# A change to a kernel

A Trainium2 kernel in raw Bass. Each change is traced through the code before it is run; then its result is given, and at the end why.

## The inputs

From the reference program:

~~~python
D_MODEL = 1024
BATCH = 1
SEQ = 256
DEPTH = 1
N_META = 16
N_HEADS = 16
N_KV_HEADS = 4
HEAD_DIM = 64
Q_PER_KV = N_HEADS // N_KV_HEADS
Q_DIM = N_HEADS * HEAD_DIM
KV_DIM = N_KV_HEADS * HEAD_DIM
WINDOW = 128
ATT_BLOCK = 128
N_BUCKETS = 32
MAX_DISTANCE = 128
SSM_EXPAND = 2
D_INNER = SSM_EXPAND * D_MODEL
SSM_HEAD_DIM = 64
N_SSM_HEADS = D_INNER // SSM_HEAD_DIM
N_GROUPS = 4
HEADS_PER_GROUP = N_SSM_HEADS // N_GROUPS
D_STATE = 128
CONV_WIDTH = 4
CONV_DIM = D_INNER + 2 * N_GROUPS * D_STATE
CHUNK = 128
DT_MIN = 0.001
DT_MAX = 0.1
N_EXPERTS = 32
TOP_K = 4
D_FF = D_MODEL
SWIGLU_ALPHA = 1.702
SWIGLU_LIMIT = 7.0
MOE_BLOCK = 256
N_BRANCHES = 2
EPS = 1e-5
IN_SIZES = (Q_DIM, KV_DIM, KV_DIM, D_INNER, CONV_DIM, N_SSM_HEADS, N_BRANCHES * D_MODEL)
IN_DIM = sum(IN_SIZES)
kernel_name = "hybrid_swa_ssd_moe_block"
_drawn_inputs = setup_inputs
def setup_inputs(seed: int = 0) -> dict:
    key = jax.random.key(seed)
    ks = jax.random.split(key, 24)
    def nrm(k, shape, scale):
        return jax.random.normal(k, shape, jnp.float32) * scale
    def gain(k, shape):
        return 1.0 + nrm(k, shape, 0.02)
    dt0 = jnp.exp(jax.random.uniform(ks[8], (DEPTH, N_SSM_HEADS), jnp.float32)
                  * (math.log(DT_MAX) - math.log(DT_MIN)) + math.log(DT_MIN))
    return {
        "x": nrm(ks[0], (BATCH, SEQ, D_MODEL), 1.0),
        "meta_tokens": nrm(ks[1], (N_META, D_MODEL), 1.0),
        "rel_bias": nrm(ks[2], (N_BUCKETS, N_HEADS), 0.5),
        "norm_mix_g": gain(ks[3], (DEPTH, D_MODEL)),
        "w_in": nrm(ks[4], (DEPTH, D_MODEL, IN_DIM), D_MODEL ** -0.5),
        "attn_sinks": nrm(ks[5], (DEPTH, N_HEADS), 0.5),
        "conv_w": nrm(ks[6], (DEPTH, CONV_WIDTH, CONV_DIM), CONV_WIDTH ** -0.5),
        "conv_b": nrm(ks[7], (DEPTH, CONV_DIM), 0.01),
        "dt_bias": dt0 + jnp.log(-jnp.expm1(-dt0)),
        "a_log": jnp.log(jax.random.uniform(ks[9], (DEPTH, N_SSM_HEADS), jnp.float32, 1.0, 16.0)),
        "d_skip": gain(ks[10], (DEPTH, N_SSM_HEADS)),
        "ssm_norm_g": gain(ks[11], (DEPTH, D_INNER)),
        "w_attn_br": nrm(ks[12], (DEPTH, Q_DIM, D_MODEL), Q_DIM ** -0.5),
        "w_ssm_br": nrm(ks[13], (DEPTH, D_INNER, D_MODEL), D_INNER ** -0.5),
        "w_out": nrm(ks[14], (DEPTH, D_MODEL, D_MODEL), D_MODEL ** -0.5),
        "norm_ffn_g": gain(ks[15], (DEPTH, D_MODEL)),
        "w_router": nrm(ks[16], (DEPTH, D_MODEL, N_EXPERTS), D_MODEL ** -0.5),
        "b_router": nrm(ks[17], (DEPTH, N_EXPERTS), 0.01),
        "w_exp_in": nrm(ks[18], (DEPTH, N_EXPERTS, D_MODEL, 2 * D_FF), D_MODEL ** -0.5),
        "b_exp_in": nrm(ks[19], (DEPTH, N_EXPERTS, 2 * D_FF), 0.01),
        "w_exp_out": nrm(ks[20], (DEPTH, N_EXPERTS, D_FF, D_MODEL), D_FF ** -0.5),
        "b_exp_out": nrm(ks[21], (DEPTH, N_EXPERTS, D_MODEL), 0.01),
        "norm_final_g": gain(ks[22], (D_MODEL,)),
    }
def setup_inputs(seed=0):
    import zlib
    import numpy as np
    out = dict(_drawn_inputs(seed))
    spreads = {}
    factors = {'attn_sinks': 8.0, 'b_exp_in': 8.0, 'b_exp_out': 8.0, 'norm_final_g': 2.83}
    for name, (base, spread) in spreads.items():
        noise = np.random.default_rng([zlib.crc32(name.encode()), seed]).standard_normal(out[name].shape)
        drawn = base * np.exp(spread * noise) if base else spread * noise
        out[name] = jnp.asarray(drawn.astype(out[name].dtype))
    for name, factor in factors.items():
        out[name] = (out[name] * factor).astype(out[name].dtype)
    return out
~~~

## The kernel

This version passes the check below. Parts that the changes do not touch are left out, as marked.

~~~python
import math
from contextlib import ExitStack
import numpy as np
import concourse.bass as bass
from concourse import mybir
F32 = mybir.dt.float32
BF16 = mybir.dt.bfloat16
U32 = mybir.dt.uint32
I32 = mybir.dt.int32
ALU = mybir.AluOpType
ACT = mybir.ActivationFunctionType
AX = mybir.AxisListType.X
P = 128
D = 1024
KT = D // P
META = 16
SEQ = 256
NT = META + SEQ
BLK = 128
HEADS, KV, HD = 16, 4, 64
NB, MAXD, WINDOW = 32, 128, 128
DI = 2048
SH = 32
# ... lines 24 to 27 left out
E = 32
FF = 1024
CAP = 64
PASSES = SEQ // CAP
EPS = 1e-5
# ... lines 33 to 39 left out
SLOTS = 12
SLOT = 2048
FSLOTS = 7
PARTS = 6
BUF = 2 * SLOT
NEG = -1e30
VL = 400
LK = NT + META + BLK
def distance_one_hots():
# ... lines 49 to 56 left out
    oh = np.zeros((NB + 1, 2, VL), np.float32)
# ... lines 58 to 61 left out
    def __init__(self, eng, sem, base=0):
        self.eng, self.sem, self.base, self.n = eng, sem, base, 0
    def link(self, ins):
        self.n += 1
        ins.then_inc(self.sem, 1)
        self.eng.wait_ge(self.sem, self.base + self.n)
def hybrid_layer(nc, x, meta, rel, g_mix, w_in, sinks, conv_w, conv_b, dt_bias, a_log, d_skip, g_ssm,
                 w_att, w_ssm, w_out, g_ffn, w_rt, b_rt, w1, b1, w2, b2, g_fin, c_sq, c_oh, out):
    ctx = ExitStack()
    with ctx:
        def sb(name, shape, dt=F32):
            return ctx.enter_context(nc.sbuf_tensor(name, shape, dt))
        def sem(name):
            return ctx.enter_context(nc.semaphore(name))
        ring = sb("ring", [P, SLOTS, SLOT])
        squares = sb("squares", [P, 5, P])
        ident, tri_le, tri_gt, ones, iota2 = (squares[:, i, :] for i in range(5))
        wdt = sb("wdt", [P, KT, SH])
        wrt = sb("wrt", [P, KT, E])
        rows = sb("rows", [P, 2, P])
        cols = sb("cols", [P, 152])
        col_cw, col_cb = cols[:, 0:96], cols[:, 96:120]
        col_gmix, col_gffn, col_gssm = cols[:, 120:128], cols[:, 128:136], cols[:, 136:152]
        dtb, alog, dskip, brt = (sb(n, [P, 32]) for n in ("dtb", "alog", "dskip", "brt"))
        sink_nat, sink_p = sb("sink_nat", [P, HEADS]), sb("sink_p", [P, HEADS])
        half_neg = sb("half_neg", [P, 8])
        ssq, rstd = sb("ssq", [P, 8]), sb("rstd", [P, 8])
        dts = sb("dts", [P, 7, 96])
# ... lines 90 to 93 left out
        arena = sb("arena", [P, 25408])
        def at(off, *shape, dt=F32):
            n = int(np.prod(shape))
            words = n if dt != BF16 else n // 2
            v = arena[:, off:off + words]
            if dt != F32:
                v = v.bitcast(dt)
            if len(shape) == 1:
                return v
            names = "abcd"[:len(shape)]
            return v.rearrange(f"p ({' '.join(names)}) -> p {' '.join(names)}",
                               **{names[i]: shape[i] for i in range(len(shape))})
# ... lines 106 to 110 left out
        R = 11520
# ... lines 112 to 137 left out
        sq_scratch = at(R + 12544, 512)
        yT = at(S0, 16, SEQ)
        mT = at(0, KT, SEQ)
# ... lines 141 to 158 stand in the diff
        SM = R + 13312
        gsel = at(SM, 2, CAP, dt=BF16)
        bsel = at(SM + 64, CAP, dt=BF16)
        pos = at(SM + 96, 2, 40)
        wtok = at(SM + 176, 2, 40)
        ident3 = at(SM + 256, 40)
        ofl = at(SM + 296, 8)
# ... lines 166 to 177 stand in the diff
        bias_rows = nc.dram_tensor("bias_rows", (HEADS, 2, VL), F32, kind="Internal").ap()
        slot_loaded = [sem(f"slot_loaded{i}") for i in range(SLOTS)]
        slot_used = sem("slot_used")
        even_loaded = [sem(f"even_loaded{i}") for i in range(PARTS)]
        odd_loaded = [sem(f"odd_loaded{i}") for i in DOUBLED]
        x_in, const_in, vec_in, row_in, rel_in = (sem(n) for n in ("x_in", "const_in", "vec_in", "row_in", "rel_in"))
        toep_out, toep_in, xres_in, b1_in, b1_spread, b2_in, gfin_in, out_done = (sem(n) for n in (
            "toep_out", "toep_in", "xres_in", "b1_in", "b1_spread", "b2_in", "gfin_in", "out_done"))
        dve_chain, act_chain = sem("dve_chain"), sem("act_chain")
        zeros_set, sq_done, ssq_ready, rstd_ready, un_ready, acc_final, tail_chain = (sem(n) for n in (
            "zeros_set", "sq_done", "ssq_ready", "rstd_ready", "un_ready", "acc_final", "tail_chain"))
        tile_ready, tile_saved = sem("tile_ready"), sem("tile_saved")
        rows_T, cols_saved, tab_ready, avec_ready, avec_saved = (sem(n) for n in (
            "rows_T", "cols_saved", "tab_ready", "avec_ready", "avec_saved"))
        a_ready, cum_ready, decay_ready, alog_exp, nabs_ready, dt_exp = (sem(n) for n in (
            "a_ready", "cum_ready", "decay_ready", "alog_exp", "nabs_ready", "dt_exp"))
        qk_ready, logit_done, max_ready, exp_ready, p_ready, pt_ready, ptm_saved, ptb_saved, pv_ready, ya_saved = (
            sem(n) for n in ("qk_ready", "logit_done", "max_ready", "exp_ready", "p_ready", "pt_ready",
                             "ptm_saved", "ptb_saved", "pv_ready", "ya_saved"))
        conv_ready, csig_ready, xs_ready, tr_ready, tr_saved, xdec0_ready, st0_ready, st0_saved, z_ready, z_saved = (
            sem(n) for n in ("conv_ready", "csig_ready", "xs_ready", "tr_ready", "tr_saved", "xdec0_ready",
                             "st0_ready", "st0_saved", "z_ready", "z_saved"))
        au_ready, seg_ready, e_ready, m_ready, y_ready, y_done, yn_ready = (sem(n) for n in (
# ... lines 201 to 209 stand in the diff
                             "esig_ready", "hs_ready", "hT_ready", "hT_saved"))
        b_ready, gw_ready, ye_saved, last_sc_ready, fin_ready = (sem(n) for n in (
            "b_ready", "gw_ready", "ye_saved", "last_sc_ready", "fin_ready"))
        def cols_of(w, c0, kt=KT, k0=0, n=256):
            return w[k0 * P:(k0 + kt) * P, c0:c0 + n].rearrange("(k p) c -> p k c", p=P)
        def slot_view(s, *shape):
            names = "abc"[:len(shape)]
            return ring[:, s, 0:int(np.prod(shape))].rearrange(
                f"p ({' '.join(names)}) -> p {' '.join(names)}", **{names[i]: shape[i] for i in range(len(shape))})
        chunks = []
        def add(*parts):
# ... lines 221 to 226 left out
        for j in range(2):
            for r in range(0, 4, 2):
                parts = []
# ... lines 230 to 241 left out
        def att_branch_chunk(dp):
            parts = []
# ... lines 244 to 247 left out
            return add(*parts)
        ca = [att_branch_chunk(dp) for dp in range(2)]
        cs = []
        for dp in range(4):
            if dp >= 2:
                ca.append(att_branch_chunk(dp))
# ... lines 254 to 265 stand in the diff
        T_X = 23
        T_Y = T_X + 24
        T_END = T_Y + 16
# ... lines 269 to 274 left out
        released = [None] * FRONT
        released[ck], released[cvv] = (tile_ready, T_K + 2), (tile_ready, T_V + 3)
        for i, n in enumerate(cq):
            released[n] = (tile_ready, T_Q[2 * i + 1] + 1)
        for i, n in enumerate(cx):
            released[n] = (tile_ready, T_X + 2 * i + 2)
        for i, pair in enumerate(cz):
            for n in pair:
                released[n] = (z_ready, 2 * i + 2)
        for dp in range(4):
            for n in cg[dp]:
# ... lines 286 to 293 stand in the diff
            return bank[4 if it else 7]
        GATE_FIRST = 5
        gate_before = [int(t in (1, 4, 6)) for t in range(8)]
# ... lines 297 to 302 left out
        def expert_arrived(eng, i, t, pair, odd):
            _, loaded = expert_buf(i, odd)
            eng.wait_ge(loaded, (pair if i in DOUBLED else t) * 16 + 16)
        w1_v = w1.rearrange("e (s p k) c -> e s p (k c)", p=P, k=2)
        w2_v = w2.rearrange("e (h p r) n -> e h p (r n)", p=P, r=4)
        def expert_sources(e, ahead=0):
            one = bass.ds(e, 1)
            src = [w1_v[ahead:][one, s].rearrange("e p f -> p (e f)") for s in range(4)]
            src += [w2_v[ahead:][one, h].rearrange("e p f -> p (e f)") for h in range(2)]
            return src
        G_PASS, EXP = E + 2, E + 1
        block = ctx.enter_context(nc.Block())
        @block.sync
        def _(sp):
            sp.dma_start(xin[:, 1:3, :], x.rearrange("(c p) d -> p c d", p=P)).then_inc(x_in, 16)
            sp.dma_start(xin[0:META, 0, :], meta).then_inc(x_in, 16)
            sp.wait_ge(row_in, 5 * 16)
            def fetch(i, src, odd):
                dst, loaded = expert_buf(i, odd)
                if i >= 4:
                    dst = dst.rearrange("p (c f) -> p c f", c=2)
                sp.dma_start(dst, src).then_inc(loaded, 16)
            sources = expert_sources(0), expert_sources(1)
            for n, parts in enumerate(chunks):
                if n == ca[0] + FSLOTS + 1:
                    sp.wait_ge(y_done, 8)
                    for i in range(2):
                        fetch(i, sources[0][i], 0)
# ... lines 331 to 351 stand in the diff
                    fetch(i, sources[i], odd)
            def single(sources, odd, used):
                for i in range(DOUBLED.stop, PARTS):
                    sp.wait_ge(slot_used, used + (i + 1))
                    fetch(i, sources[i], odd)
            def step(e, odd, used):
                sources, following = expert_sources(e), expert_sources(e, 1)
                doubled(following, 1 - odd, used)
                single(sources, odd, used)
            def last_two(used):
                single(expert_sources(E - 2), 0, used)
                sources = expert_sources(E - 1)
# ... lines 364 to 374 left out
            with sp.If(more):
# ... lines 376 to 383 left out
                sp.wait_ge(slot_used, PASSES * E * PARTS - PARTS + 1)
            sp.wait_ge(slot_used, E * PARTS - PARTS + 1)
            sp.dma_start(gfin, bass.AP(g_fin.tensor, 0, [[0, P], [1, D]])).then_inc(gfin_in, 16)
            for c in range(2):
                sp.wait_ge(fin_ready, c + 1)
                sp.dma_start(out[c * P:(c + 1) * P, :], fin[:, c, :]).then_inc(out_done, 16)
            sp.wait_ge(out_done, 32)
        @block.gpsimd
# ... lines 392 to 398 stand in the diff
                pool.tensor_tensor(rstd[:, a:b], ssq[:, a:b], half_neg[:, a:b],
                                   ALU.pow).then_inc(rstd_ready, 1)
            rsqrt(0)
            for dst, src, n in ((dtb, dt_bias, SH), (alog, a_log, SH), (dskip, d_skip, SH), (brt, b_rt, E),
                                (sink_nat, sinks, HEADS)):
                pool.dma_start(dst[:, :], bass.AP(src.tensor, 0, [[0, P], [1, n]])).then_inc(vec_in, 16)
            pool.dma_start(wdt[:, :, :], cols_of(w_in, COL_DT, n=SH)).then_inc(vec_in, 16)
            pool.dma_start(wrt[:, :, :].rearrange("p (s k) e -> p s k e", k=2), w_rt.rearrange("(s p k) e -> p s k e", p=P, k=2)).then_inc(vec_in, 16)
# ... lines 407 to 412 left out
            with nc.allow_non_contiguous_dma(reason="short runs of the bias"):
                pool.dma_start(toep[:, :, 0:META], toeplitz(0, 0, META)).then_inc(toep_in, 16)
                pool.dma_start(toep[:, :, META:NT], toeplitz(META, 1, SEQ)).then_inc(toep_in, 16)
                pool.dma_start(toep[:, :, NT:NT + META], toeplitz(BLK, 0, META)).then_inc(toep_in, 16)
                pool.dma_start(toep[:, :, NT + META:LK], toeplitz(BLK + META, 1, BLK)).then_inc(toep_in, 16)
            for n in range(1, 7):
                rsqrt(n)
                if n == 2:
                    pool.wait_ge(y_done, 8)
                    pool.dma_start(xres, x.rearrange("(c p) d -> p c d", p=P)).then_inc(xres_in, 16)
                    pool.wait_ge(tile_ready, T_END)
                    pool.dma_start(b1raw[0:E, :], b1).then_inc(b1_in, 16)
# ... lines 425 to 432 stand in the diff
                        pool.dma_start(ysb[CAP * half:CAP * half + E, :], b2[:, 512 * half:512 * half + 512]).then_inc(b2_in, 16)
        @block.scalar
        def _(act):
# ... lines 436 to 438 left out
            act.dma_start(rows[0:96, 0, :], conv_w.rearrange("w (i c) -> (w i) c", c=P)).then_inc(row_in, 16)
            act.dma_start(rows[96:120, 0, :], conv_b.rearrange("(i c) -> i c", c=P)).then_inc(row_in, 16)
            act.dma_start(rows[0:8, 1, :], g_mix.rearrange("(i c) -> i c", c=P)).then_inc(row_in, 16)
            act.dma_start(gffn4[0:4, :], g_ffn.rearrange("(s c) -> s c", s=4)).then_inc(row_in, 16)
            act.dma_start(rows[8:24, 1, :], g_ssm.rearrange("(i c) -> i c", c=P)).then_inc(row_in, 16)
            def squared(ins, val):
                ins.then_inc(sq_done, 1)
                act.wait_ge(sq_done, val)
            act.wait_ge(x_in, 32)
            act.wait_ge(zeros_set, 1)
            for c, r in ((0, META), (1, P), (2, P)):
                squared(sc.activation(uT.rearrange("p k n -> p (k n)")[0:r, 0:D], xin[0:r, c, :], ACT.Square,
                                      accum_out=ssq[0:r, c:c + 1]), c + 1)
# ... lines 452 to 464 left out
            def saved(ins):
# ... lines 466 to 488 left out
            def att_exp(t):
                act.wait_ge(max_ready, t + 1)
                for half in range(2):
                    for n, (a, b) in enumerate(((0, NT), (NT, LK))):
                        ch.link(sc.activation(logit[:, t % 2, half, a:b], logit[:, t % 2, half, a:b], ACT.Exp,
                                              bias=stats[:, 1, 2 * half + n:2 * half + n + 1],
                                              accum_out=stats[:, 3, 2 * half + n:2 * half + n + 1]))
# ... lines 496 to 582 left out
            for it in range(8):
# ... lines 584 to 588 left out
                squared(sc.activation(sq_scratch, zy[:, c, 512 * g:512 * g + 512], ACT.Square,
                                      accum_out=ssq[:, it:it + 1]), 3 + it + 1)
            for i in range(16):
# ... lines 592 to 616 stand in the diff
            def expert(t):
                for half in range(2):
                    act.wait_ge(glu_ready, t * 2 + half + 1)
                    sc.activation(sig[:, half, :], glu[:, half, :], ACT.Sigmoid, scale=ALPHA).then_inc(esig_ready, 1)
                s2_save(t + 1)
                for half in range(2):
                    act.wait_ge(hT_ready, t * 2 + half + 1)
                    sc.activation(hT[:, half, :, :], bank[4 + half][:, 0:256].rearrange("p (b n) -> p b n", b=2),
                                  ACT.Copy).then_inc(hT_saved, 1)
                act.wait_ge(slot_used, t * PARTS + PARTS)
                sc.activation(ysb, bank[6][:, :], ACT.Copy).then_inc(ye_saved, 1)
            act.wait_ge(s2_ready, 1)
            sc.activation(s2[:, 0:P], bank[6][:, 0:P], ACT.Copy).then_inc(ye_saved, 1)
            sc.activation(s2[:, P:SEQ], bank[6][:, P:SEQ], ACT.Copy).then_inc(s2_saved, 1)
# ... lines 631 to 635 left out
                with act.Fori(E, PASSES * E) as t:
                    expert(t)
# ... lines 638 to 644 stand in the diff
            ch = Chain(dve, dve_chain)
            def done(ins, s, val):
                ins.then_inc(s, 1)
                dve.wait_ge(s, val)
            ch.link(v.memset(half_neg[:, :], -0.5))
            ch.link(v.memset(ssq[:, :], 1.0))
# ... lines 651 to 808 left out
            def ssd_post(it):
# ... lines 810 to 815 left out
                for i in range(2):
                    for j in range(2):
                        src = bank[2 + j][:, :].rearrange("p (q i o d) -> p q i o d", q=2, i=2, o=2)[:, :, i, i, :]
# ... lines 819 to 831 left out
            for it in range(8):
# ... lines 833 to 838 left out
                    group_scale(0)
                if it == 5:
# ... lines 841 to 846 stand in the diff
                    dve.wait_ge(b1_in, 16)
                    ch.link(v.tensor_copy(b1all[0:E, :], b1raw[0:E, :]))
                    ch.link(v.tensor_tensor(b1raw[0:E, :], b1raw[0:E, :], b1all[0:E, :], ALU.subtract))
                    ch.link(v.tensor_copy(b1mid[0:E, :], b1raw[0:E, :]))
                    ch.link(v.tensor_tensor(b1raw[0:E, :], b1raw[0:E, :], b1mid[0:E, :], ALU.subtract))
                    done(v.tensor_copy(b1lo[0:E, :], b1raw[0:E, :]), b1_ready, 1)
# ... lines 853 to 912 stand in the diff
                ins.then_inc(g_ready, 1)
            def bias_row(col):
                v.tensor_copy(bsel[0:3 * E, :], ident3[0:3 * E, bass.ds(col, 1)].to_broadcast([3 * E, CAP])).then_inc(b_ready, 1)
# ... lines 916 to 921 left out
            def usel_save(n):
                dve.wait_ge(gat_ready, n + 1)
                v.tensor_tensor(usel, bank[7][:, :].rearrange("p (k s) -> p k s", k=KT),
                                col_gffn.unsqueeze(2).to_broadcast([P, KT, CAP]), ALU.mult).then_inc(usel_ready, 1)
            def expert(t, e, b):
                for half in range(2):
# ... lines 928 to 932 left out
                    done(v.tensor_scalar(glu[:, half, :], hv[:, :, 0], LIMIT, None, ALU.min), glu_ready, t * 2 + half + 1)
                    ch.link(v.tensor_scalar(lin[:, half, :], hv[:, :, 1], -LIMIT, LIMIT, ALU.max, ALU.min))
                    ch.link(v.scalar_tensor_tensor(lin[:, half, :], lin[:, half, :], 1.0, glu[:, half, :], ALU.add, ALU.mult))
                    dve.wait_ge(esig_ready, t * 2 + half + 1)
                    v.tensor_tensor(hsw[:, half, :], lin[:, half, :], sig[:, half, :], ALU.mult).then_inc(hs_ready, 1)
                usel_save(t + b + 1)
# ... lines 939 to 946 stand in the diff
                    w2x = gwt.rearrange("p c (h s) -> p c h s", h=2)[:, :, :, 0:E]
# ... lines 948 to 954 stand in the diff
            first_of_pass(None)
            base = ch.n
# ... lines 957 to 962 left out
            with dve.If(more):
                after = ch.n
                EXTRA = 1
                with dve.Fori(0, PASSES - 1) as b:
                    ch.base, ch.n = b * (EXTRA + E * PER) + after, 0
                    dve.wait_ge(gw_ready, b * EXP + (EXP + 1))
# ... lines 969 to 975 left out
                        expert(b * E + e + E, e, b + 1)
            tail = Chain(dve, tail_chain)
# ... lines 978 to 984 stand in the diff
                for n in range(2):
                    ins = v.scalar_tensor_tensor(fin[:, c, 512 * n:512 * n + 512], bank[2 * c + n][:, :], rstd[:, 4 + c:5 + c],
# ... lines 987 to 989 left out
        def _(pe):
            tn = nc.tensor
            def mm(o, lhsT, rhs, first, last):
                return tn.matmul(o, lhsT, rhs, start=first, stop=last, skip_group_check=True)
# ... lines 994 to 1117 left out
            def conv_transposes(i):
# ... lines 1119 to 1124 left out
                src = bT[:, i, :] if i < 4 else xs[:, i % 3, :]
# ... lines 1126 to 1216 left out
            for i in range(16):
# ... lines 1218 to 1221 left out
                for c in range(2):
                    ins = tn.transpose(b[:, P * c:P * c + P], zy[:, c, P * i:P * i + P], ident)
                ready(ins)
                if i in (3, 7):
                    branch(1, (i // 4,))
            for j in range(2, 12):
# ... lines 1228 to 1276 stand in the diff
                    for part in range(3):
                        for c in range(2):
                            ins = mm(bank[7][:, CAP * k:CAP * k + CAP], upart[:, part, c, P * k:P * k + P],
                                     gsel[:, c, :], part == 0 and c == 0, part == 2 and c == 1)
                ins.then_inc(gat_ready, 1)
# ... lines 1282 to 1294 left out
            def expert(t, b, pair, odd):
# ... lines 1296 to 1300 left out
                pe.wait_ge(usel_ready, t + b + 1)
                for i in range(4):
                    expert_arrived(pe, i, t, pair, odd)
                    w = expert_buf(i, odd)[0].rearrange("p (k h m c r) -> p k h m c r", k=2, h=2, c=2, r=4)
                    for half in range(2):
                        for kk in range(2):
                            k = 2 * i + kk
                            for c in range(2):
                                ins = mm(bank[4 + half][64 * c:64 * c + 64, :], usel[:, k, :], w[:, kk, half, :, c, :],
                                         False, k == KT - 1)
                        if i == 3 and half == 0:
                            ins.then_inc(hid_ready, 1)
# ... lines 1313 to 1318 stand in the diff
                    pe.wait_ge(hs_ready, t * 2 + half + 1)
                    for q in range(2):
                        ins = tn.transpose(bank[4 + half][:, P * q:P * q + P], hsw[:, half, q::2], ident)
                    ins.then_inc(hT_ready, 1)
                pe.wait_ge(s2_saved, t + 2)
                for half in range(2):
# ... lines 1325 to 1327 left out
                    for c in range(2):
                        for q in range(2):
                            for n in range(2):
                                ins = mm(bank[6][64 * n:64 * n + 64, :], hT[:, half, q, 64 * c:64 * c + 64],
# ... lines 1332 to 1340 stand in the diff
                for odd in range(2):
                    expert(pair * 2 + odd, 0, pair, odd)
            more = pe.value_load(ofl[0:1, 0:1].bitcast(I32), min_val=0, max_val=1)
            with pe.If(more):
                with pe.Fori(0, PASSES - 1) as b:
                    gather(b * G_PASS + G_PASS)
# ... lines 1347 to 1385 left out
~~~

## The check

Each version is built for the chip and then run in the instruction-level simulator with its race detector on. The run must end, and the outputs must be finite and agree with the reference within bounds. A version can fail by a data race, a semaphore race, a deadlock, NaN or inf, wrong values, a read of memory that it has not written, or a refusal by the build. The simulator fills memory that was never written with NaN and refuses most reads of bytes that still belong to an earlier tile.

## Change 1, to the kernel above

~~~diff
--- before.py
+++ after.py
@@ -141,18 +141,20 @@
         gsig = ring[:, SLOTS - 2:SLOTS, :].rearrange("p s (a b) -> p (s a) b", b=512)
         gmul = at(R + 12288, 2, 512)
         gffn4 = at(2176, 256)
-        acc = xres = ures = at(4224, 2, D)
-        un = at(R + 4096, 2, D)
-        u2T = at(2176, KT, SEQ)
+        acc = xres = at(4224, 2, D)
+        squared_out = at(R + 4096, 512)
+        u2T = at(R + 12288, KT, P)
         upart = at(R + 10240, 3, 2, D, dt=BF16)
         b1raw = at(R + 10240, 2 * FF)
         b1all = at(10496, 2 * FF, dt=BF16)
         b1mid, b1lo = at(R + 4096, 2 * FF, dt=BF16), at(R + 5120, 2 * FF, dt=BF16)
-        ysb = at(4224, 512)
-        rt = at(4736, 16, 64)
-        glu, sig = at(4736, 2, 256), at(5248, 2, 256)
-        s2 = at(5760, SEQ)
-        gwt = at(6016, 2, P)
+        ysb, glu = at(R + 12288, 512), at(R + 12800, 2, 256)
+        sig = at(4224, 2, 256)
+        s2 = wdt[:, :, :].rearrange("p k h -> p (k h)")
+        gwt = rows[:, :, :]
+        router_words = dts[:, :, :].rearrange("p a b -> p (a b)")
+        lg, mk, left, off, expl = (router_words[:, 64 * i:64 * i + 64].rearrange("p (c e) -> p c e", c=2) for i in range(5))
+        gsel0 = router_words[:, 320:448].rearrange("p (c n) -> p c n", c=2)
         usel = at(R + 4096, KT, CAP)
         hT = at(R + 4608, 2, 2, P)
         lin = hsw = at(R + 5120, 2, 256)
@@ -166,12 +168,10 @@
         maskb = at(SM + 304, 2, E, dt=BF16)
         tri_lt_b, ones_b = at(SM + 336, P, dt=BF16), at(SM + 400, P, dt=BF16)
         topv, negm, wsum = at(SM + 464, 2, 8), at(SM + 480, 2, 1), at(SM + 484, 2, 1)
-        topi = at(SM + 488, 2, 8).bitcast(U32)
-        topf, tope = at(SM + 504, 2, 8), at(SM + 520, 2, 8)
         def ring_pair(j):
             return ring[:, 2 * j:2 * j + 2, :].rearrange("p s w -> p (s w)")
         even_bufs = [at(6400, BUF), ring_pair(4), at(R, BUF), at(R + 6144, BUF), ring_pair(1), ring_pair(5)]
-        odd_bufs = [ring_pair(0), ring_pair(2), ring_pair(3), at(0, BUF)]
+        odd_bufs = [ring_pair(3), ring_pair(2), ring_pair(0), at(0, BUF)]
         DOUBLED = range(len(odd_bufs))
         gfin, fin = odd_bufs[0][:, 0:D], odd_bufs[0][:, D:3 * D].rearrange("p (c d) -> p c d", c=2)
         bank = [ctx.enter_context(nc.psum_tensor(f"bank{i}", [P, 512], F32)) for i in range(8)]
@@ -201,9 +201,10 @@
             "au_ready", "seg_ready", "e_ready", "m_ready", "y_ready", "y_done", "yn_ready"))
         gate_ready, gate_saved, branch_used, gsig_ready, m_done, h_ready, h_done = (sem(n) for n in (
             "gate_ready", "gate_saved", "branch_used", "gsig_ready", "m_done", "h_ready", "h_done"))
-        u2_ready, u2_saved, lg_ready, b2_cleared, topexp_in, topexp_ready, mask_ready, rank_ready, up_done, resid_done = (
-            sem(n) for n in ("u2_ready", "u2_saved", "lg_ready", "b2_cleared", "topexp_in", "topexp_ready", "mask_ready", "rank_ready", "up_done", "resid_done",
-                             ))
+        u2_ready, u2_saved, u2_last_saved, lg_ready, b2_cleared, topexp_in, topexp_ready, mask_ready, rank_ready, u_ready = (
+            sem(n) for n in ("u2_ready", "u2_saved", "u2_last_saved", "lg_ready", "b2_cleared", "topexp_in", "topexp_ready",
+                             "mask_ready", "rank_ready", "u_ready"))
+        wo_half, gat_half, usel_half = sem("wo_half"), sem("gat_half"), sem("usel_half")
         b1_ready, flag_ready, hid_ready = sem("b1_ready"), sem("flag_ready"), sem("hid_ready")
         g_ready, gat_ready, s2_ready, s2_saved, usel_ready, glu_ready, esig_ready, hs_ready, hT_ready, hT_saved = (
             sem(n) for n in ("g_ready", "gat_ready", "s2_ready", "s2_saved", "usel_ready", "glu_ready",
@@ -254,12 +255,15 @@
             cs.append([add((K8, cols_of(w_ssm, 256 * dp, k0=k0))) for k0 in (0, 8)])
         co = [add((lambda s: slot_view(s, 2, 1024), cols_of(w_out, 0, kt=2, k0=2 * i, n=1024))) for i in range(4)]
         FRONT = len(chunks)
-        loaded_at, seen = [], [0] * SLOTS
+        slot_of = [n % FSLOTS for n in range(FRONT - 4)] + [4, 5, 0, 1]
+        loaded_at, seen, before, held = [], [0] * SLOTS, [], [None] * SLOTS
         for n, parts in enumerate(chunks):
-            seen[n % FSLOTS] += 16 * len(parts)
-            loaded_at.append(seen[n % FSLOTS])
+            seen[slot_of[n]] += 16 * len(parts)
+            loaded_at.append(seen[slot_of[n]])
+            before.append(held[slot_of[n]])
+            held[slot_of[n]] = n
         def arrived(eng, n):
-            eng.wait_ge(slot_loaded[n % FSLOTS], loaded_at[n])
+            eng.wait_ge(slot_loaded[slot_of[n]], loaded_at[n])
         T_U, T_K, T_V = 0, 8, 10
         T_DT, T_DTT = 17, 19
         T_Q = [13, 14, 15, 16, 18, 20, 21, 22]
@@ -286,8 +290,6 @@
                 released[n] = (gate_ready, 2 * dp + 2)
             for bi, n in enumerate((ca[dp], *cs[dp])):
                 released[n] = (branch_used, branch_order.index((dp, bi)) + 1)
-        for n in co:
-            released[n] = (h_ready, 2)
         def z_bank(it):
             return bank[5 if it else 3]
         def cb_bank(it):
@@ -331,21 +333,24 @@
                 if n == co[0]:
                     sp.wait_ge(tile_ready, T_END)
                     fetch(2, sources[0][2], 0)
+                if n == co[2]:
+                    sp.wait_ge(*released[held[FSLOTS - 1]])
+                    fetch(0, sources[1][0], 1)
                 if n >= FSLOTS:
-                    sp.wait_ge(*released[n - FSLOTS])
+                    sp.wait_ge(*released[before[n]])
                 for dst, src in parts:
-                    sp.dma_start(dst(n % FSLOTS), src).then_inc(slot_loaded[n % FSLOTS], 16)
+                    sp.dma_start(dst(slot_of[n]), src).then_inc(slot_loaded[slot_of[n]], 16)
             def first_experts():
                 sp.wait_ge(branch_used, 12)
                 fetch(3, sources[0][3], 0)
                 fetch(4, sources[0][4], 0)
                 sp.wait_ge(m_done, 8)
                 fetch(5, sources[0][5], 0)
-                sp.wait_ge(h_ready, 2)
-                for i in range(3):
+                sp.wait_ge(wo_half, 1)
+                fetch(1, sources[1][1], 1)
+                sp.wait_ge(h_ready, 3)
+                for i in range(2, 4):
                     fetch(i, sources[1][i], 1)
-                sp.wait_ge(lg_ready, 1)
-                fetch(3, sources[1][3], 1)
             def doubled(sources, odd, used):
                 for i in DOUBLED:
                     sp.wait_ge(slot_used, used + (i + 1))
@@ -392,7 +397,7 @@
         def _(pool):
             pool.dma_start(ohs[0:NB + 1, :, :], c_oh).then_inc(rel_in, 16)
             pool.dma_start(tab[0:NB, 0, :], rel).then_inc(rel_in, 16)
-            norms = ((0, 3), (0, 4), (4, 8), (0, 1), (1, 2), (4, 5), (5, 6))
+            norms = ((0, 3), (0, 4), (4, 8), (4, 5), (5, 6), (4, 5), (5, 6))
             def rsqrt(n):
                 pool.wait_ge(ssq_ready, n + 1)
                 a, b = norms[n]
@@ -425,8 +430,8 @@
                     pool.wait_ge(b1_ready, 1)
                     pool.dma_start(b1all[E:2 * E, :], b1mid[0:E, :]).then_inc(b1_spread, 16)
                     pool.dma_start(b1all[2 * E:3 * E, :], b1lo[0:E, :]).then_inc(b1_spread, 16)
-                if n == 3:
-                    pool.wait_ge(up_done, 1)
+                if n == 4:
+                    pool.wait_ge(lg_ready, 2)
                     pool.memset(ysb, 0.0).then_inc(b2_cleared, 1)
                     pool.wait_ge(b2_cleared, 1)
                     for half in range(2):
@@ -592,25 +597,36 @@
                 act.wait_ge(tile_ready, T_Y + i + 1)
                 saved(sc.activation(yT[:, i, :], bank[4 + i % 4][:, 0:SEQ], ACT.Copy,
                                     scale=col_gssm[:, i:i + 1]))
-            for c in range(2):
-                act.wait_ge(h_done, 2 * c + 2)
-                act.wait_ge(b1_spread, 32)
-                squared(sc.activation(un[:, c, :], acc[:, c, :], ACT.Square, accum_out=ssq[:, c:c + 1]), 11 + c + 1)
-                for k in range(KT):
-                    if k % 4 == 0:
-                        act.wait_ge(u2_ready, 2 * c + k // 4 + 1)
-                    ins = sc.activation(u2T[:, k, P * c:P * c + P], bank[4 + 2 * c + k // 4][:, P * (k % 4):P * (k % 4) + P],
+            def h_square(c, n):
+                act.wait_ge(h_done, n + 1 if c == 0 else 3 + 2 * n)
+                squared(sc.activation(squared_out, acc[:, c, 512 * n:512 * n + 512], ACT.Square,
+                                      accum_out=ssq[:, 2 * c + n:2 * c + n + 1]), 11 + 2 * c + n + 1)
+            def u2_save(group, c, ks):
+                act.wait_ge(u2_ready, group)
+                for k in ks:
+                    ins = sc.activation(u2T[:, k, :], bank[4 + 2 * c + k // 4][:, P * (k % 4):P * (k % 4) + P],
                                         ACT.Copy, scale=col_gffn[:, k:k + 1])
-                    if k % 4 == 3:
-                        ins.then_inc(u2_saved, 1)
+                ins.then_inc(u2_saved, 1)
+            def u_norm(c):
+                act.wait_ge(u2_ready, 2 if c == 0 else 5)
+                act.wait_ge(rstd_ready, 4 + c)
+                sc.activation(acc[:, c, :], acc[:, c, :], ACT.Copy, scale=rstd[:, 4 + c:5 + c]).then_inc(u_ready, 1)
+            act.wait_ge(b1_spread, 32)
+            h_square(0, 0)
+            h_square(0, 1)
+            u2_save(1, 0, range(4))
+            u2_save(2, 0, range(4, 8))
+            h_square(1, 0)
+            u_norm(0)
+            act.wait_ge(lg_ready, 1)
+            u2_save(3, 1, range(4))
+            h_square(1, 1)
+            u2_save(4, 1, (4, 5))
+            u_norm(1)
             act.wait_ge(topexp_in, 1)
             for c in range(2):
-                ins = sc.activation(tope[:, c, 0:4], topv[:, c, 0:4], ACT.Exp, bias=negm[:, c, :],
-                                    accum_out=wsum[:, c, :])
-                if c:
-                    ins.then_inc(topexp_ready, 1)
-                else:
-                    ch.link(ins)
+                ins = sc.activation(expl[:, c, :], lg[:, c, :], ACT.Exp, bias=negm[:, c, :])
+            ins.then_inc(topexp_ready, 1)
             def s2_save(n):
                 act.wait_ge(s2_ready, n + 1)
                 sc.activation(s2, bank[6][:, 0:SEQ], ACT.Copy).then_inc(s2_saved, 1)
@@ -638,7 +654,7 @@
             for i in range(4):
                 act.wait_ge(last_sc_ready, i + 1)
                 squared(sc.activation(glu.rearrange("p a b -> p (a b)"), bank[i][:, :], ACT.Square,
-                                      accum_out=ssq[:, i:i + 1]), 13 + i + 1)
+                                      accum_out=ssq[:, i:i + 1]), 15 + i + 1)
         @block.vector
         def _(dve):
             v = nc.vector
@@ -841,6 +857,13 @@
                     group_norm(0)
             group_scale(1)
             group_norm(1)
+            ch.link(v.tensor_tensor(tri_lt_b, tri_le, ident, ALU.subtract))
+            ch.link(v.tensor_copy(ones_b, ones))
+            ch.link(v.memset(pos, -1.0))
+            ch.link(v.memset(wtok, 0.0))
+            ch.link(v.memset(ident3, 0.0))
+            for i in range(3):
+                ch.link(v.tensor_copy(ident3[E * i:E * i + E, 0:E], ident[E * i:E * i + E, E * i:E * i + E]))
             dve.wait_ge(gsig_ready, 8)
             for d in range(8):
                 if d == 6:
@@ -853,60 +876,52 @@
                 dve.wait_ge(branch_used, branch_done(d // 2))
                 ch.link(v.tensor_tensor(gmul[:, d % 2, :], gsig[:, d, :], bank[d % 4][:, :], ALU.mult))
                 done(v.tensor_tensor(mT[:, d, :], gmul[:, d % 2, 0:256], gmul[:, d % 2, 256:512], ALU.add), m_done, d + 1)
-            dve.wait_ge(xres_in, 16)
+            def h_save(c, s0, s1, count):
+                n = s0 // 2
+                done(v.tensor_copy(acc[:, c, :].rearrange("p (s k q) -> p s q k", s=4, k=2)[:, s0:s1, :, :],
+                                   bank[2 * c + n][:, 256 * (s0 % 2):256 * (s0 % 2) + 256 * (s1 - s0)].rearrange(
+                                       "p (s q k) -> p s q k", s=s1 - s0, k=2)), h_done, count)
+            def h_scale(c):
+                dve.wait_ge(sq_done, 11 + 2 * c + 2)
+                ch.link(v.tensor_tensor(ssq[:, 4 + c:5 + c], ssq[:, 2 * c:2 * c + 1], ssq[:, 2 * c + 1:2 * c + 2], ALU.add))
+                done(v.tensor_scalar(ssq[:, 4 + c:5 + c], ssq[:, 4 + c:5 + c], 1.0 / D, EPS, ALU.mult, ALU.add), ssq_ready, 4 + c)
+            def choose(c):
+                dve.wait_ge(lg_ready, c + 1)
+                dve.wait_ge(rstd_ready, 4 + c)
+                ch.link(v.scalar_tensor_tensor(lg[:, c, :], bank[4 + 2 * c][:, 0:E], rstd[:, 4 + c:5 + c], brt[:, :],
+                                               ALU.mult, ALU.add))
+                ch.link(v.max(topv[:, c, :], lg[:, c, :]))
+                ch.link(v.tensor_scalar(negm[:, c, :], topv[:, c, 0:1], -1.0, None, ALU.mult))
+                ch.link(v.memset(topv[:, c, 4:8], 3e38))
+                ch.link(v.match_replace(left[:, c, :], topv[:, c, :], lg[:, c, :], -3e38))
+                done(v.tensor_tensor(maskb[:, c, :], lg[:, c, :], left[:, c, :], ALU.not_equal), mask_ready, c + 1)
+                ch.link(v.tensor_tensor(mk[:, c, :], lg[:, c, :], left[:, c, :], ALU.not_equal))
+            dve.wait_ge(h_ready, 1)
+            h_save(0, 0, 2, 1)
+            h_save(0, 2, 4, 2)
+            h_scale(0)
+            dve.wait_ge(h_ready, 2)
+            h_save(1, 0, 2, 3)
+            dve.wait_ge(h_ready, 3)
+            h_save(1, 2, 3, 4)
+            h_save(1, 3, 4, 5)
+            h_scale(1)
+            dve.wait_ge(u2_ready, 5)
+            v.tensor_tensor(u2T[:, 6:8, :], bank[5][:, 256:512].rearrange("p (k n) -> p k n", k=2),
+                            col_gffn[:, 6:8].unsqueeze(2).to_broadcast([P, 2, P]), ALU.mult).then_inc(u2_last_saved, 1)
+            choose(0)
+            choose(1)
+            done(v.tensor_scalar(off, mk, -1000.0, 1000.0, ALU.mult, ALU.add), topexp_in, 1)
+            dve.wait_ge(rank_ready, 1)
+            ch.link(v.tensor_tensor(pos[:, :, 0:E], bank[5][:, 0:64].rearrange("p (c e) -> p c e", c=2), off, ALU.add))
             for c in range(2):
-                dve.wait_ge(h_ready, c + 1)
-                for n in range(2):
-                    done(v.tensor_tensor(acc[:, c, 512 * n:512 * n + 512], bank[2 * c + n][:, :],
-                                         xres[:, c, 512 * n:512 * n + 512], ALU.add), h_done, 2 * c + n + 1)
-                dve.wait_ge(sq_done, 12 + c)
-                done(v.tensor_scalar(ssq[:, c:c + 1], ssq[:, c:c + 1], 1.0 / D, EPS, ALU.mult, ALU.add), ssq_ready, 4 + c)
-                dve.wait_ge(rstd_ready, 4 + c)
-                dve.wait_ge(b1_spread, 32)
-                done(v.tensor_scalar(un[:, c, :].rearrange("p (s k q) -> p s q k", s=4, k=2),
-                                     acc[:, c, :].rearrange("p (s q k) -> p s q k", s=4, k=2),
-                                     rstd[:, c:c + 1], None, ALU.mult), un_ready, 4 + c)
-                ch.link(v.tensor_copy(upart[:, 0, c, :], un[:, c, :]))
-                dve.wait_ge(resid_done, c + 1)
-                ch.link(v.tensor_tensor(ures[:, c, :], un[:, c, :], upart[:, 0, c, :], ALU.subtract))
-                ch.link(v.tensor_copy(upart[:, 1, c, :], ures[:, c, :]))
-                ch.link(v.tensor_tensor(ures[:, c, :], ures[:, c, :], upart[:, 1, c, :], ALU.subtract))
-                done(v.tensor_copy(upart[:, 2, c, :], ures[:, c, :]), up_done, c + 1)
-            ch.link(v.tensor_tensor(tri_lt_b, tri_le, ident, ALU.subtract))
-            ch.link(v.tensor_copy(ones_b, ones))
-            ch.link(v.memset(pos, -1.0))
-            ch.link(v.memset(wtok, 0.0))
-            ch.link(v.memset(ident3, 0.0))
-            for i in range(3):
-                ch.link(v.tensor_copy(ident3[E * i:E * i + E, 0:E], ident[E * i:E * i + E, E * i:E * i + E]))
-            dve.wait_ge(lg_ready, 1)
-            lg, mk = rt[:, 0:2, 0:E], rt[:, 4:6, 0:E]
-            oh, woh = (rt[:, r0:r0 + 4, :].rearrange("p r q -> p (r q)").rearrange("p (c k e) -> p c k e", c=2, k=4)
-                       for r0 in (8, 12))
-            ch.link(v.tensor_tensor(lg, bank[4][:, 0:64].rearrange("p (c e) -> p c e", c=2),
-                                    brt[:, :].unsqueeze(1).to_broadcast([P, 2, E]), ALU.add))
-            for c in range(2):
-                ch.link(v.max(topv[:, c, :], lg[:, c, :]))
-                ch.link(v.max_index(topi[:, c, :], topv[:, c, :], lg[:, c, :]))
-                ch.link(v.tensor_copy(topf[:, c, :], topi[:, c, :]))
-            done(v.tensor_scalar(negm, topv[:, :, 0:1], -1.0, None, ALU.mult), topexp_in, 1)
-            for c in range(2):
-                ch.link(v.tensor_tensor(oh[:, c, :, :], iota2[:, 0:E].unsqueeze(1).to_broadcast([P, 4, E]),
-                                        topf[:, c, 0:4].unsqueeze(2).to_broadcast([P, 4, E]), ALU.is_equal))
-                ch.link(v.tensor_reduce(mk[:, c, :], oh[:, c, :, :].rearrange("p k e -> p e k"), AX, ALU.add))
-            done(v.tensor_copy(maskb, mk), mask_ready, 1)
+                ins = v.tensor_scalar(gsel0[:, c, :], iota2[:, 0:CAP], pos[:, c, 0:1], None, ALU.is_equal)
+            ins.then_inc(g_ready, 1)
             dve.wait_ge(topexp_ready, 1)
+            ch.link(v.tensor_tensor(expl, expl, mk, ALU.mult))
+            ch.link(v.tensor_reduce(wsum, expl, AX, ALU.add))
             ch.link(v.reciprocal(wsum, wsum))
-            ch.link(v.tensor_tensor(tope[:, :, 0:4], tope[:, :, 0:4], wsum.to_broadcast([P, 2, 4]), ALU.mult))
-            for c in range(2):
-                ch.link(v.tensor_tensor(woh[:, c, :, :], oh[:, c, :, :],
-                                        tope[:, c, 0:4].unsqueeze(2).to_broadcast([P, 4, E]), ALU.mult))
-                ch.link(v.tensor_reduce(wtok[:, c, 0:E], woh[:, c, :, :].rearrange("p k e -> p e k"), AX, ALU.add))
-            dve.wait_ge(rank_ready, 1)
-            ps = pos[:, :, 0:E]
-            ch.link(v.scalar_tensor_tensor(ps, bank[5][:, 0:64].rearrange("p (c e) -> p c e", c=2), 1.0, mk,
-                                           ALU.add, ALU.mult))
-            ch.link(v.tensor_scalar(ps, ps, -1.0, None, ALU.add))
+            ch.link(v.tensor_tensor(wtok[:, :, 0:E], expl, wsum.to_broadcast([P, 2, E]), ALU.mult))
             def slots_of(col):
                 for c in range(2):
                     ins = v.tensor_scalar(gsel[:, c, :], iota2[:, 0:CAP], pos[:, c, bass.ds(col, 1)], None, ALU.is_equal)
@@ -939,8 +954,14 @@
                 slots_of(e + 2)
                 bias_row(e + 1)
                 slot_weights(e + 1, t + 2)
+            def split_u(c):
+                ch.link(v.tensor_copy(upart[:, 0, c, :], acc[:, c, :]))
+                for part in range(1, 3):
+                    ch.link(v.tensor_tensor(acc[:, c, :], acc[:, c, :], upart[:, part - 1, c, :], ALU.subtract))
+                    ch.link(v.tensor_copy(upart[:, part, c, :], acc[:, c, :]))
             def first_of_pass(b):
-                slots_of(0)
+                if b is not None:
+                    slots_of(0)
                 bias_row(0)
                 if b is None:
                     ch.link(v.memset(gwt, 0.0))
@@ -948,7 +969,17 @@
                     v.tensor_copy(w2x, wtok[:, :, 0:E].unsqueeze(2).to_broadcast([P, 2, 2, E])).then_inc(gw_ready, 1)
                     ch.link(v.tensor_reduce(ofl[:, 1:2], bank[5][:, 64:96], AX, ALU.max))
                     done(v.tensor_scalar(ofl[:, 0:1].bitcast(I32), ofl[:, 1:2], float(CAP), None, ALU.is_gt), flag_ready, 1)
-                usel_save(0 if b is None else b * EXP)
+                if b is None:
+                    dve.wait_ge(gat_half, 1)
+                    done(v.tensor_tensor(usel[:, 0:4, :], bank[6][:, 0:256].rearrange("p (k s) -> p k s", k=4),
+                                            col_gffn[:, 0:4].unsqueeze(2).to_broadcast([P, 4, CAP]), ALU.mult), usel_half, 1)
+                    dve.wait_ge(gat_ready, 1)
+                    v.tensor_tensor(usel[:, 4:8, :], bank[7][:, 0:256].rearrange("p (k s) -> p k s", k=4),
+                                    col_gffn[:, 4:8].unsqueeze(2).to_broadcast([P, 4, CAP]), ALU.mult).then_inc(usel_ready, 1)
+                    for c in range(2):
+                        split_u(c)
+                else:
+                    usel_save(b * EXP)
                 slots_of(1)
                 slot_weights(0, 1 if b is None else b * E + 1)
             PER = 4
@@ -978,7 +1009,7 @@
             tail.link(v.memset(ofl[:, 2:3], 0.0))
             dve.wait_ge(gfin_in, 16)
             for c in range(2):
-                dve.wait_ge(sq_done, 13 + 2 * c + 2)
+                dve.wait_ge(sq_done, 15 + 2 * c + 2)
                 tail.link(v.tensor_tensor(ssq[:, 4 + c:5 + c], ssq[:, 2 * c:2 * c + 1], ssq[:, 2 * c + 1:2 * c + 2], ALU.add))
                 done(v.tensor_scalar(ssq[:, 4 + c:5 + c], ssq[:, 4 + c:5 + c], 1.0 / D, EPS, ALU.mult, ALU.add), ssq_ready, 6 + c)
                 dve.wait_ge(rstd_ready, 6 + c)
@@ -1228,49 +1259,71 @@
                 if branch_order[j][1]:
                     pe.wait_ge(tile_saved, T_Y + 8 * branch_order[j][1])
                 branch(j)
-            def ffn_transposes(c):
-                pe.wait_ge(un_ready, 4 + c)
-                for k in range(KT):
-                    ins = tn.transpose(bank[4 + 2 * c + k // 4][:, P * (k % 4):P * (k % 4) + P], un[:, c, P * k:P * k + P], ident)
-                    if k % 4 == 3:
-                        ins.then_inc(u2_ready, 1)
-            def router(c):
-                for k in range(KT):
-                    if k % 4 == 0:
-                        pe.wait_ge(u2_saved, 2 * c + k // 4 + 1)
-                    ins = mm(bank[4][:, E * c:E * c + E], u2T[:, k, P * c:P * c + P], wrt[:, k, :], k == 0, k == KT - 1)
+            def w_out_part(c, i, ns):
+                wo = slot_view(slot_of[co[i]], 2, 1024)
+                for n in ns:
+                    for k in range(2):
+                        ins = mm(bank[2 * c + n][:, :], mT[:, 2 * i + k, BLK * c:BLK * c + BLK],
+                                 wo[:, k, 512 * n:512 * n + 512], False, i == 3 and k == 1)
                 return ins
             def residual(c):
-                pe.wait_ge(h_done, 2 * c + 2)
                 for n in range(2):
-                    ins = mm(bank[2 * c + n][:, :], ident, acc[:, c, 512 * n:512 * n + 512], True, True)
-                ins.then_inc(resid_done, 1)
+                    pe.wait_ge(m_done, 5 + 2 * c + n)
+                    mm(bank[2 * c + n][:, :], ident, xres[:, c, 512 * n:512 * n + 512], True, False)
+            def ffn_transposes(c, ks, saved):
+                pe.wait_ge(h_done, saved)
+                for k in ks:
+                    b = bank[5 if c and k >= 6 else 4 + 2 * c + k // 4]
+                    ins = tn.transpose(b[:, P * (k % 4):P * (k % 4) + P], acc[:, c, P * k:P * k + P], ident)
+                ins.then_inc(u2_ready, 1)
+            def router(c, ks):
+                for k in ks:
+                    ins = mm(bank[4 + 2 * c][:, 0:E], u2T[:, k, :], wrt[:, k, :], k == 0, k == KT - 1)
+                return ins
+            pe.wait_ge(xres_in, 16)
             for c in range(2):
-                for i in range(4):
+                residual(c)
+                for i in range(2):
                     arrived(pe, co[i])
-                    if c == 0:
-                        pe.wait_ge(m_done, max(6, 2 * i + 2))
-                    wo = slot_view(co[i] % FSLOTS, 2, 1024)
-                    for k in range(2):
-                        for n in range(2):
-                            ins = mm(bank[2 * c + n][:, :], mT[:, 2 * i + k, BLK * c:BLK * c + BLK],
-                                     wo[:, k, 512 * n:512 * n + 512], i == 0 and k == 0, i == 3 and k == 1)
-                    if i == 3:
-                        ins.then_inc(h_ready, 1)
-                    if c and i == 1:
-                        ffn_transposes(0)
-                    if c and i == 2:
-                        router(0)
-                        residual(0)
-            residual(1)
-            ffn_transposes(1)
-            router(1).then_inc(lg_ready, 1)
-            pe.wait_ge(mask_ready, 1)
+                    ins = w_out_part(c, i, range(2))
+            ins.then_inc(wo_half, 1)
+            pe.wait_ge(m_done, 8)
+            for i in range(2, 4):
+                arrived(pe, co[i])
+                ins = w_out_part(0, i, range(2))
+            ins.then_inc(h_ready, 1)
+            w_out_part(1, 2, (0,))
+            ffn_transposes(0, range(4), 1)
+            ffn_transposes(0, range(4, 8), 2)
+            w_out_part(1, 3, (0,)).then_inc(h_ready, 1)
+            w_out_part(1, 2, (1,))
+            pe.wait_ge(u2_saved, 2)
+            router(0, range(KT)).then_inc(lg_ready, 1)
+            ffn_transposes(1, range(4), 3)
+            w_out_part(1, 3, (1,)).then_inc(h_ready, 1)
+            pe.wait_ge(u2_saved, 3)
+            router(1, range(4))
+            ffn_transposes(1, (4, 5), 4)
+            ffn_transposes(1, (6, 7), 5)
+            pe.wait_ge(u2_saved, 4)
+            router(1, (4, 5))
+            pe.wait_ge(u2_last_saved, 1)
+            router(1, (6, 7)).then_inc(lg_ready, 1)
+            pe.wait_ge(mask_ready, 2)
             mm(bank[5][:, 0:E], tri_lt_b, maskb[:, 0, :], True, True)
             mm(bank[5][:, E:2 * E], ones_b, maskb[:, 0, :], True, False)
             mm(bank[5][:, E:2 * E], tri_lt_b, maskb[:, 1, :], False, True)
             mm(bank[5][:, 2 * E:3 * E], ones_b, maskb[:, 0, :], True, False)
             mm(bank[5][:, 2 * E:3 * E], ones_b, maskb[:, 1, :], False, True).then_inc(rank_ready, 1)
+            def gather_first():
+                pe.wait_ge(u_ready, 2)
+                pe.wait_ge(g_ready, 1)
+                for k in range(KT):
+                    for c in range(2):
+                        ins = mm(bank[6 + k // 4][:, CAP * (k % 4):CAP * (k % 4) + CAP], acc[:, c, P * k:P * k + P], gsel0[:, c, :], c == 0, c == 1)
+                    if k == 3:
+                        ins.then_inc(gat_half, 1)
+                ins.then_inc(gat_ready, 1)
             def gather(n):
                 pe.wait_ge(g_ready, n + 1)
                 for k in range(KT):
@@ -1313,6 +1366,7 @@
                     ins.then_inc(slot_used, 1)
                 gather_wait = t * 1 + b * 2 + 1
                 gather(gather_wait)
+                pe.wait_ge(b2_in, 32)
                 scatter(t)
                 weight_transposes(t + b + 1)
                 for half in range(2):
@@ -1332,9 +1386,9 @@
                                          w[:, c, q, 512 * n:512 * n + 512],
                                          half == 0 and c == 0 and q == 0, half == 1 and c == 1 and q == 1)
                     ins.then_inc(slot_used, 1)
-            gather(0)
+            gather_first()
+            pe.wait_ge(usel_half, 1)
             weight_transposes(0)
-            pe.wait_ge(b2_in, 32)
             pe.wait_ge(b1_spread, 32)
             pe.wait_ge(flag_ready, 1)
             with pe.Fori(0, E // 2) as pair:
~~~

### Trace

**Step 1, the hunks in order.**
- Arena: `acc`/`xres` at 4224; `squared_out`; `u2T` at R+12288; `ysb, glu` move to R+12288 and R+12800; `sig` to 4224; `s2`, `gwt` and the router words alias `wdt`, `rows` and `dts`. `upart` stays.
- `topi`, `topf`, `tope` go; `odd_bufs` is permuted.
- Semaphores `u2_last_saved`, `u_ready`, `wo_half`, `gat_half`, `usel_half` come; `up_done` and `resid_done` go.
- `slot_of`, `before`, `held` replace `n % FSLOTS`; the `co` chunks sit in slots 4, 5, 0, 1.
- SP: earlier odd fetches, with `wo_half` and `h_ready` 3.
- Pool: `norms`, and the b2 load after `lg_ready` 2.
- ACT: half squares, `u2_save`, `u_norm`, `expl`, and `sq_done` counts moved by two.
- DVE: constants earlier, `h_save`, `h_scale`, `choose`, `gsel0`, `split_u`, a halved first `usel`.
- PE: the residual is put first in banks 0-3, transposes are interleaved, `gather_first` comes, and `b2_in` is waited for inside `expert`.

**Step 2, ring slots.** The `co` chunks use 4, 5, 0, 1. The odd buffers are slots 6-7, 4-5, 0-1 and arena 0-4096. `fetch(1, sources[1][1], 1)` overwrites slots 4-5 after `wo_half`, which PE raises after `co[0]` and `co[1]` have served both token blocks. Slots 0-1 and arena 0-4096 (`mT` is 0-2048) wait for `h_ready` 3, raised by the last `w_out_part(1, 3, (1,))`. `sp.wait_ge(*released[before[n]])` guards each reused `co` slot. `fetch(0, sources[1][0], 1)` waits for slot 6's last chunk. Any other earlier user of slot 7 stands in left-out lines.

**Step 3, residual and banks 0-3.** Does the residual overwrite a gate product still being read? `gmul` reads `bank[d % 4]`. The residual of bank `2c+n` waits for `m_done` 5+2c+n, so bank 0 waits for d=4 and bank 3 for d=7. It starts its bank with `True`, and the output matmuls add with `False`. For c=0, i=0 and 1 need mT 0-3, covered by `m_done` 6. `h_save(0, ...)` overwrites `xres[:,0]` after `h_ready` 1, later than that residual's read. This holds.

**Step 4, h counts.** `h_done` goes 1, 2, 3, 4, 5. `h_square` waits for 1, 2, 3, 5; the transposes of c=1 wait for 3, 4, 5. For c=1 the halves of bank 3 save s=2 and s=3, which are the words for k 4,5 and 6,7. The squares raise `sq_done` to 12, 13, 14, 15, and `h_scale` waits for 13 and 15. `ssq_ready` 4 and 5 let Pool run n=3 and n=4, giving `rstd_ready` 4 and 5. The final squares therefore begin at 16, as the new constants say.

**Step 5, router.** `u2_ready` goes 1, 2, 3, 4, 5. `router(0)` writes bank 4 after `u2_saved` 2, so both saves out of banks 4 and 5 are complete. ACT refills `u2T` after `lg_ready` 1; DVE's write of k 6,7 waits for `u2_ready` 5, raised after `router(0)` on PE, and matmuls complete in program order. `router(1)` starts bank 6 after `u2_saved` 3. No wait cycle appears: ACT waits for `lg_ready` 1, PE needs only `u2_saved` 2 for it, and DVE's `h_scale(1)` needs `sq_done` 15 from ACT afterwards.

**Step 6, dead storage.** The five 64-word router tensors and `gsel0` end at 448 of the 672 words of `dts`. `s2` takes 8*32 = 256 words of `wdt`; `gwt` takes 256 words of `rows`. Their earlier readers belong to phases before the router. `squared_out` lies over `b1mid`, and ACT waits for `b1_spread` 32 first.

**Step 7, first gather.** `gather_first` reads `acc` after `u_ready` 2 and `gsel0` after `g_ready` 1, and writes banks 6 and 7. `choose(1)` has read bank 6 by then, since it precedes the `gsel0` writes on DVE and its link waits. `slots_of(1)` makes `g_ready` 2, which is what `gather(1)` wants.

**Step 8, the moved `ysb` and `glu`.** Which bytes do they share? `ysb` is 512 words, R+12288 to R+12800. `glu` is 2*256 words, R+12800 to R+13312. `upart = at(R + 10240, 3, 2, D, dt=BF16)` holds 6144 bf16 elements, and `words = n // 2` gives 3072: R+10240 to R+13312. Each part and block takes 512 words, so part 2 of c=0 is exactly `ysb` and part 2 of c=1 is exactly `glu`. Formerly `ysb` and `glu` lay at 4224 and 4736, away from `upart`.

**Step 9, is `upart` dead when `ysb` is filled?** Pool waits for `lg_ready` 2, clears `ysb`, and starts two DMAs into partitions 0-31 and 64-95, which raise `b2_in`. `lg_ready` 2 protects the `u2T` reads of the same words. DVE goes on from `lg_ready` 2 through `choose` to `first_of_pass(None)`, and `split_u(0)` runs
`ch.link(v.tensor_copy(upart[:, part, c, :], acc[:, c, :]))`
with part=2, c=0, all 128 partitions. Does anything put this after the DMA? DVE waits for `gat_ready`, `topexp_ready`, `rank_ready`; none of them comes from Pool's b2 work. The only printed `b2_in` wait is PE's, inside `expert`, later than the first gather. So DMA and DVE write the same words with no order, and Pool's memset is equally unordered with that copy. Whichever lands last, b2 or the third part of u is lost.

**Step 10, expert 0.** PE raises `hid_ready` within i=3, finishes the hidden matmuls and issues `gather(1)`, which reads `upart[:, 2, 1, ...]` for every k. After the hidden results DVE writes `glu[:, half, :]` in the same words. DVE's lines wait for nothing that this gather raises before `glu` is written: `usel_save(t + b + 1)`, which waits for `gat_ready` 2, comes after both halves. That is a second unordered pair. Later ACT's `sc.activation(ysb, bank[6][:, :], ACT.Copy)` replaces c=0 of part 2, though every later gather still needs it. Even a serial run would have wrong bits there, possibly NaN patterns.

**Step 11, `sig` over `acc`.** `sig` overwrites 4224-4736, part of `acc[:,0]`. ACT's first sigmoid waits for `glu_ready` 1, which DVE raises after both `split_u` calls, and the first gather has finished by then. No fault here.

**Step 12, weighing.** Slot, count and bank checks close on printed waits. The overlap of `ysb`/`glu` with live `upart` does not: it is fixed arithmetic on printed offsets. The first conflict expected is the b2 fill against `split_u`, followed by `glu` against `gather(1)`. Both are unordered accesses to one SBUF range, so the race detector should report before the damaged values reach an output. Wrong values or NaN rank behind it.

Verdict before the run: it fails with a data race (chance of passing: 4 in 100).

### Result

The version failed with a data race.

~~~text
RaceCondition: Single-core race (core 0)
WRITE(arena) without proper synchronization with prior op WRITE(arena) which is Pool instruction #29, but this WRITE is only synchronized with Pool instructions through #28.
Prior Instruction I-617 :  PL Memset wait:S[lg_ready]>=2 out=[dt.float32@arena_set+23808:[[25408, 128], [1, 512]]] mode=Const constant=0  update:S[b2_cleared]++1
Current Instruction I-2519 : DVE TensorCopy wait:S[dve_chain]>=322 out=[dt.bfloat16@arena_set+47616:[[50816, 128], [1, 1024]]] in=[dt.float32@arena_set+4224:[[25408, 128], [1, 1024]]]  update:S[dve_chain]++1
~~~

## Trying a fix

Steps 8 and 9 found this: Pool's memset of `ysb` at word 23808 (R+12288) meets DVE's third-part copy at bf16 offset 47616, the same word. Step 10 covers `glu`. Both need storage outside `upart`: `ysb` also outside live `acc`, `glu` free once `split_u` ends.

~~~diff
--- before.py
+++ after.py
@@ -149,5 +149,5 @@
         b1all = at(10496, 2 * FF, dt=BF16)
         b1mid, b1lo = at(R + 4096, 2 * FF, dt=BF16), at(R + 5120, 2 * FF, dt=BF16)
-        ysb, glu = at(R + 12288, 512), at(R + 12800, 2, 256)
+        ysb, glu = at(R + 5632, 512), at(4736, 2, 256)
         sig = at(4224, 2, 256)
         s2 = wdt[:, :, :].rearrange("p k h -> p (k h)")
~~~

R+5632 to R+6144 lies between `lin` and even buffer 3. Its last printed holder, `b1lo`, is drained before ACT's saves, and these precede `lg_ready` 2. `glu` at 4736 follows `sig` and is first written after both `split_u` calls, with the first gather finished. No count changes and no space is added. The risks are a use of these words in a left-out line and a later fault that the race hid. Chance of passing: 86 in 100.

The patched version passed the check.

The run confirms that the one changed line removes the reported race and that no second fault stops the simulator's check. It does not test each new address alone, and the patched version was not run on a chip. The patch cures the fault: the storage is disjoint and no wait is added. It keeps the change's overlap of the b2 load with DVE's work. That no left-out line needs words R+5632 to R+6144 while `ysb` is live rests on the pass, not on the printed code.

## Why change 1 failed

The rule is that two accesses from different engines, or from an engine and a DMA, need an order between them if they share bytes of SBUF and at least one of them writes. Before the change the bytes of the fill and of `upart` were disjoint: `ysb` at 4224 and `glu` at 4736 shared words with `acc`, `xres` and `ures`, and not with `upart`. `pool.wait_ge(up_done, 1)` kept the fill behind the split of c=0.

The failing version would be at risk on a chip too. The Trainium skill's architecture overview calls unsynchronized concurrent access to the same memory a real hazard.

The trace in hindsight. Steps 8 and 9 decided it and hold: the words of `ysb` are a live part of `upart`, and nothing printed orders Pool's fill against `split_u(0)`. The message names the memset, which step 9 gives beside the two DMAs.

Step 2 on slot 7 and step 6 on earlier readers rest on left-out lines. So does part of step 10, since some DVE lines ahead of the `glu` write are not printed. The failing run stopped before it could test the `glu` race, and the patched version lacks that overlap. The patched version keeps the ring order, the counts, the router aliases and `sig` at 4224, so its pass supports steps 2 to 7 and 11 in the simulator.

To carry over. When a change moves a buffer, work out from the offsets every tensor that shares its new words. Check that no value still needed there is overwritten, and that every two accesses to shared words of which at least one writes are ordered, for all of those tensors and not just for the one whose end the new wait marks.
